# A change to a kernel

A Trainium2 kernel in Tile. Each change is traced through the code before it is run; then its result is given, and at the end why.

## The inputs

From the reference program:

~~~python
D_MODEL = 1024
BATCH = 1
SEQ = 2048
DEPTH = 1
GRID_W = 64
CTX_LEN = 256
D_MIX = D_MODEL
EPS = 1e-6
A_GROUPS = 4
A_WIDTH = D_MIX // 2
A_GROUP_DIM = A_WIDTH // A_GROUPS
CHUNK_A = 128
ROWS_PER_CHUNK = CHUNK_A // GRID_W
B_HEADS = 4
B_WIDTH = D_MIX - A_WIDTH
B_DV = B_WIDTH // B_HEADS
B_DK = B_DV // 2
B_KEY_WIDTH = B_HEADS * B_DK
GATE_RANK = 16
GATE_TAU = 16.0
CHUNK_B = 64
N_GROUPS = 8
EXPERTS_PER_GROUP = 8
N_EXPERTS = N_GROUPS * EXPERTS_PER_GROUP
TOP_K = 2
D_EXPERT = D_MODEL // 2
MOE_BLOCK = 128
OFF_AU = 0
OFF_AV = OFF_AU + A_WIDTH
OFF_BQ = OFF_AV + A_WIDTH
OFF_BR = OFF_BQ + B_KEY_WIDTH
OFF_BK = OFF_BR + B_WIDTH
OFF_BV = OFF_BK + B_KEY_WIDTH
OFF_BG = OFF_BV + B_WIDTH
D_IN = OFF_BG + 2 * GATE_RANK
kernel_name = 'hymba_gmlp_gla_hmoe_dit'
_drawn_inputs = setup_inputs
def setup_inputs(seed: int = 0) -> dict:
    key = jax.random.key(seed)
    ks = jax.random.split(key, 32)
    L, D = DEPTH, D_MODEL
    nrm = lambda k, shape, s: jax.random.normal(k, shape, jnp.float32) * s
    return {
        'x': nrm(ks[0], (BATCH, SEQ, D), 1.0),
        'c': nrm(ks[1], (BATCH, D), 1.0),
        'ctx': nrm(ks[2], (BATCH, CTX_LEN, D), 1.0),
        'c_ctx': nrm(ks[3], (D,), 1.0),
        'w_mod': nrm(ks[4], (L, D, 6 * D), 0.5 * D ** -0.5),
        'b_mod': nrm(ks[5], (L, 6 * D), 0.01),
        'g_norm1': 1.0 + nrm(ks[6], (L, D), 0.01),
        'w_in': nrm(ks[7], (L, D, D_IN), D ** -0.5),
        'ln_v_g': 1.0 + nrm(ks[8], (L, A_WIDTH), 0.01),
        'ln_v_b': nrm(ks[9], (L, A_WIDTH), 0.01),
        'w_sp': nrm(ks[10], (L, A_GROUPS, CHUNK_A, CHUNK_A), CHUNK_A ** -0.5),
        'b_sp': 1.0 + nrm(ks[11], (L, A_GROUPS, CHUNK_A), 0.01),
        'w_gate_up': nrm(ks[12], (L, 2, GATE_RANK, B_KEY_WIDTH), GATE_RANK ** -0.5),
        'b_gate': nrm(ks[13], (L, 2, B_KEY_WIDTH), 0.01),
        'g_gla': 1.0 + nrm(ks[14], (L, B_WIDTH), 0.01),
        'w_out': nrm(ks[15], (L, D_MIX, D), D_MIX ** -0.5),
        'g_norm2': 1.0 + nrm(ks[16], (L, D), 0.01),
        'w_router_g': nrm(ks[17], (L, D, N_GROUPS), D ** -0.5),
        'b_router_g': nrm(ks[18], (L, N_GROUPS), 0.01),
        'w_router_e': nrm(ks[19], (L, D, N_EXPERTS), D ** -0.5),
        'b_router_e': nrm(ks[20], (L, N_EXPERTS), 0.01),
        'w1': nrm(ks[21], (L, N_EXPERTS, D, D_EXPERT), D ** -0.5),
        'w3': nrm(ks[22], (L, N_EXPERTS, D, D_EXPERT), D ** -0.5),
        'w2': nrm(ks[23], (L, N_EXPERTS, D_EXPERT, D), D_EXPERT ** -0.5),
        'g_final': 1.0 + nrm(ks[24], (D,), 0.01),
    }
def setup_inputs(seed=0):
    import zlib
    import numpy as np
    out = dict(_drawn_inputs(seed))
    spreads = {}
    factors = {'ctx': 6.405,
     'c_ctx': 8.0,
     'b_mod': 4.192,
     'g_norm1': 8.0,
     'ln_v_g': 8.0,
     'ln_v_b': 8.0,
     'b_sp': 8.0,
     'b_gate': 8.0,
     'g_gla': 8.0,
     'g_norm2': 8.0,
     'b_router_g': 8.0,
     'b_router_e': 25.258,
     'g_final': 31.505}
    for name, (base, spread) in spreads.items():
        noise = np.random.default_rng([zlib.crc32(name.encode()), seed]).standard_normal(out[name].shape)
        drawn = base * np.exp(spread * noise) if base else spread * noise
        out[name] = __import__('jax').numpy.asarray(drawn.astype(out[name].dtype))
    for name, factor in factors.items():
        out[name] = (out[name] * factor).astype(out[name].dtype)
    return out
~~~

## The kernel

This version passes the check below. Parts that the changes do not touch are left out, as marked.

~~~python
from contextlib import ExitStack
import concourse.bass as bass
import concourse.tile as tile
from concourse import mybir
from concourse._compat import with_exitstack
F32 = mybir.dt.float32
F32R = mybir.dt.float32r
BF = mybir.dt.bfloat16
I32 = mybir.dt.int32
U32 = mybir.dt.uint32
AF = mybir.ActivationFunctionType
OP = mybir.AluOpType
AX = mybir.AxisListType
P = 128
S, D, LC = 2048, 1024, 256
KD = D // P
NT, NCT = S // P, LC // P
NP, NCP = NT // 2, NCT // 2
H, DK, DV, CB = 4, 64, 128, 64
G, NE, EG, F = 8, 64, 8, 512
KF = F // P
EPS = 1e-6
RS_C = 2.0 ** -65.56
@with_exitstack
def kernel_body(ctx: ExitStack, tc: tile.TileContext, a: dict, out: bass.AP):
    nc = tc.nc
    vec, act, pool, pe, sp = nc.vector, nc.scalar, nc.gpsimd, nc.tensor, nc.sync
    ctx.enter_context(tc.manual_schedule())
    const = ctx.enter_context(tc.tile_pool(name="const", bufs=1))
    dram = ctx.enter_context(tc.tile_pool(name="dram", bufs=1, space=bass.MemoryType.DRAM))
    ps1 = ExitStack()
    psp = ps1.enter_context(tc.tile_pool(name="ps", bufs=1, space=bass.MemoryType.PSUM))
    wa = ctx.enter_context(tc.tile_pool(name="wa", bufs=14))
    wb = ctx.enter_context(tc.tile_pool(name="wb", bufs=16))
    p1s = ExitStack()
    p1k = p1s.enter_context(tc.tile_pool(name="p1k", bufs=1))
    p1x = p1s.enter_context(tc.tile_pool(name="p1x", bufs=4))
    NB = {"tp": 2, "mm": 4, "aux": 2}
    def pt(tag, shape, name):
        return psp.tile(list(shape), F32, name=name, tag=tag, bufs=NB[tag])
    def dt(name, shape):
        return dram.tile(list(shape), F32, name=name)
# ... lines 43 to 46 left out
    mxD = dt("mxD", [NT, P, KD, P])
# ... lines 48 to 51 left out
    def rsqrt(sm, dst, src, scale, n):
        x = sm.tile([P, n], F32, name="rs_x", tag=f"rs_x{n}", bufs=2)
        t = sm.tile([P, n], F32, name="rs_t", tag=f"rs_t{n}", bufs=2)
        vec.tensor_scalar(x, src, scale, EPS, op0=OP.mult, op1=OP.add)
        vec.tensor_scalar(t.bitcast(I32), x.bitcast(I32), 1, 0x7FFFFFFF,
                          op0=OP.logical_shift_right, op1=OP.bitwise_xor)
        vec.tensor_scalar(dst, t, RS_C, None, op0=OP.mult)
        for _ in range(3):
            vec.scalar_tensor_tensor(t, dst, -0.5, dst, op0=OP.mult, op1=OP.mult)
            vec.tensor_tensor(t, t, x, op=OP.mult)
            vec.scalar_tensor_tensor(dst, t, 1.5, dst, op0=OP.add, op1=OP.mult)
    def split_w(raw, hi, lo):
        act.activation(hi, raw, AF.Copy)
        vec.tensor_tensor(lo, raw, hi.bitcast(F32), op=OP.subtract)
    def mm3(o, lh, ll, wh, wl, start, stop):
        pe.matmul(o, lh, wh, start=start, stop=False)
        pe.matmul(o, lh, wl, start=False, stop=False)
        pe.matmul(o, ll, wh, start=False, stop=stop)
    def wraw(stg, src, n, per, cols, tag="x", bufs=2):
        out_ = []
        for k0 in range(0, n, per):
            m = min(per, n - k0)
            raw = stg.tile([P, m, cols], F32, name="raw", tag=tag, bufs=bufs)
            sp.dma_start(out=raw, in_=src[:, k0:k0 + m])
            out_.append(raw)
        return out_
    def wsplit1(raw, wp, hs, ls):
        m, cols = raw.shape[1], raw.shape[2]
        hi = wp.tile([P, m, cols], F32R, name="hi", tag="w")
        lo = wp.tile([P, m, cols], F32R, name="lo", tag="w")
        split_w(raw, hi, lo)
        hs += [hi[:, i] for i in range(m)]
        ls += [lo[:, i] for i in range(m)]
    def cload(name, shape, src=None, dt=F32, p=const):
        t = p.tile(list(shape), dt, name=name)
        sp.dma_start(out=t, in_=a[name] if src is None else src)
        return t
    es = ExitStack()
    wk = es.enter_context(tc.tile_pool(name="p1a", bufs=1))
    XT = {}
    def xload(pr):
        isc = pr < 0
        XT[pr] = []
        for t in range(2):
            x = wk.tile([P, D], F32, name="x", tag="x", bufs=2)
            r0 = (2 * (pr + NCP if isc else pr) + t) * P
            sp.dma_start(out=x, in_=(a["ctx"] if isc else a["x"])[r0:r0 + P])
            XT[pr].append(x)
    cs = cload("cs", [P, KD, 2])
    sig = const.tile([P, KD, 2], F32, name="sig")
    act.activation(sig, cs, AF.Silu)
    aT = const.tile([P, KD, 2], F32, name="aT")
    shT = const.tile([P, KD, 2], F32, name="shT")
    mrow = wa.tile([2, 2, 512], F32, name="mrow0", tag="w"), wa.tile([2, 2, 512], F32, name="mrow1", tag="w")
    bmod = wa.tile([2, D], F32, name="bmod0", tag="w"), wa.tile([2, D], F32, name="bmod1", tag="w")
    mtile = [wb.tile([P, D], F32, name="wt", tag="w") for _ in range(2 * KD)]
# ... lines 108 to 110 left out
        sp.dma_start(out=mtile[i], in_=a["w_modA"][i // KD, i % KD])
# ... lines 112 to 115 left out
    sp.dma_start(out=bmod[1], in_=a["b_mod"][:, D:2 * D].to_broadcast([2, D]))
# ... lines 117 to 120 left out
    trs = wk.tile([P, 4, P], F32R, name="trs")
# ... lines 122 to 124 left out
    wuw = wk.tile([98, H, 2, DK], F32, name="wuw", tag="la")
# ... lines 126 to 130 left out
        sp.dma_start(out=wuw[96:98, :, d, :],
                     in_=a["b_gate"][d:d + 1].rearrange("r (h k) -> r h k", h=H).to_broadcast([2, H, DK]))
    wuw = wuw.rearrange("r h d k -> r (h d k)")
    wup = wk.tile([98, 512], F32R, name="wup")
    wuh = wk.tile([98, 512], F32R, name="wuh", tag="lah")
    isb = wk.tile([98, 2], F32, name="isb")
# ... lines 137 to 140 left out
    dec = p1k.tile([P, 2 * (NT + NCT), H], F32, name="dec")
    qh, ql, rh, rl = [], [], [], []
    kgh, kgl, vh, vl, uh, ul, ah, al = ([] for _ in range(8))
    zgT = [wk.tile([98, P], F32R, name=f"zgT{i}") for i in range(2)]
    for z in zgT:
        vec.memset(z[96:98].bitcast(F32), 1.0)
    sf = [wk.tile([64, 512], F32, name=f"sf{i}") for i in range(2)]
    vec.memset(sf[0], 0.0)
    tt = wk.tile([P, 4, P], F32, name="tt")
    wsp = wk.tile([P, 4, P], F32, name="wsp")
    lng = wk.tile([P, 4], F32, name="lng")
    nsf = 0
    SSQ = {}
    def xsq(pr):
        ss = SSQ[pr] = wk.tile([P, 2], F32, name="ss", tag="ss")
        for t in range(2):
            sq = wk.tile([P, D], BF, name="sq", tag="ke")
            act.activation(sq, XT[pr][t], AF.Square, accum_out=ss[:, t:t + 1])
    def xnorm(pr):
        rs = wk.tile([P, 2], F32, name="rs", tag="rs")
        rsqrt(wk, rs, SSQ[pr], 1.0 / D, 2)
        for t in range(2):
            vec.tensor_scalar(XT[pr][t], XT[pr][t], rs[:, t:t + 1], None, op0=OP.mult)
    XH, XL = {}, {}
    def xhl_new(pr, g):
        for X, n in ((XH, "xh"), (XL, "xl")):
            if g == 0:
                X[pr] = []
            X[pr].append(p1x.tile([P, 2, 256], F32R, name=n, tag=n))
        return XH[pr][-1], XL[pr][-1]
    def xtr(pr, g):
# ... lines 172 to 178 left out
        xf = wk.tile([P, 2, 256], F32, name="xf", tag="xf", bufs=2)
# ... lines 180 to 184 left out
        vec.tensor_tensor(xl, xf, xh.bitcast(F32), op=OP.subtract)
        if not isc:
            pool.dma_start(out=xD[pr, :, 2 * g:2 * g + 2], in_=xf)
    LHL = {}
    KG, PV, KZ, VV, LA, PB, PR, KDt, KE = ({} for _ in range(9))
    def lhs(pr, t, k):
        ts = slice(t * P, (t + 1) * P)
        return XH[pr][k // 2][:, k % 2, ts], XL[pr][k // 2][:, k % 2, ts]
    def kv_mm(pr, t, k0, k1):
        ti = 2 * pr + t
# ... lines 195 to 201 left out
        if k1 == KD:
            kz = KZ[ti] = wk.tile([P, 352], F32, name="kz", tag="kz", bufs=2)
            act.activation(kz[:, 0:288], KG[ti], AF.Copy)
            zh = wk.tile([P, 32], F32R, name="zh", tag="zh")
# ... lines 206 to 208 left out
            VV[ti] = wk.tile([P, 512], F32, name="vv", tag="vv", bufs=2)
# ... lines 210 to 212 left out
    def zg_t(ti):
        pz = pt("tp", [96, P], "pz")
        pe.transpose(pz, KZ[ti][:, 256:352], ident)
        vec.tensor_copy(zgT[ti % 2][0:96], pz)
    def lg_mm(ti):
        lg = pt("aux", [P, 512], "lg")
        pe.matmul(lg, zgT[ti % 2], wup, start=True, stop=True)
        LA[ti] = wk.tile([P, 512], F32, name="la", tag="la")
        e1 = wk.tile([P, 512], F32, name="e1", tag="e1")
        act.activation(e1, lg, AF.Abs)
        act.activation(e1, e1, AF.Exp, scale=-1.0)
        act.activation(e1, e1, AF.Ln, bias=1.0)
        vec.scalar_tensor_tensor(LA[ti], lg, 0.0, e1, op0=OP.min, op1=OP.subtract)
        LHL[ti] = [wk.tile([P, 512], F32R, name=n, tag=n) for n in ("lah", "lal")]
        split_w(LA[ti], *LHL[ti])
    def pb_mm(ti):
# ... lines 229 to 232 left out
        def sums(ps, tri):
            for d in range(2):
                for i in range(2):
                    pe.matmul(ps[:, d], tri[d], lav[i][:, d], start=i == 0, stop=i == 1)
# ... lines 237 to 245 left out
        if not isc:
            en = wk.tile([P, 2, H, DK], F32, name="en", tag="e1")
            act.activation(en, pb, AF.Exp, scale=-1.0)
            KE[ti] = wk.tile([P, H, 2, DK], F32, name="ke", tag="ke")
            for d in range(2):
                vec.tensor_tensor(KE[ti][:, :, d], kk, en[:, d], op=OP.mult)
        er = wk.tile([P, 2, H, DK], F32, name="er", tag="er")
        act.activation(er, pr_, AF.Exp)
        KDt[ti] = wk.tile([P, H, 2, DK], F32, name="kd", tag="kd")
        for d in range(2):
            vec.tensor_tensor(KDt[ti][:, :, d], kk, er[:, d], op=OP.mult)
        if not isc:
            eb = wk.tile([P, 512], F32, name="eb", tag="lal")
# ... lines 259 to 261 left out
    def pk_tr(ti):
        pk = pt("tp", [P, 512], "pk")
        for h in range(H):
            pe.transpose(pk[:, h * P:(h + 1) * P], KE[ti][:, h].rearrange("p d k -> p (d k)"), ident)
        kt = wk.tile([P, 512], F32, name="kt", tag="er")
        vec.tensor_copy(kt, pk)
        pool.dma_start(out=kveD[ti, :, 0:512], in_=kt)
    def pkv_mm(ti):
        nonlocal nsf
        ci = 2 * (ti + NCT)
        for c in range(2):
# ... lines 273 to 282 left out
            kb = wk.tile([P, 512], F32, name="kb", tag="kb", bufs=2)
# ... lines 284 to 289 left out
    sc = [p1k.tile([P, 512], F32, name=f"sc{i}") for i in range(2)]
    pool.memset(sc[0][64:128], 0.0)
    nsb = 0
    def back(ci, tag="kbb"):
        nonlocal nsb
        s0, s1 = sc[nsb % len(sc)], sc[(nsb + 1) % len(sc)]
        nsb += 1
        kb = wk.tile([P, 512], F32, name="kbb", tag=tag, bufs=2)
        sp.dma_start(out=kb[64:128], in_=kvbD[ci])
        for h in range(H):
            hs = slice(h * P, (h + 1) * P)
            pool.tensor_scalar(s1[64:128, hs], s0[64:128, hs], dec[64:128, ci, h:h + 1], None, op0=OP.mult)
        pool.tensor_tensor(s1[64:128], s1[64:128], kb[64:128], op=OP.add)
    T = NT - 1
    PU, PAV, GU, GA = {}, {}, {}, {}
    def u_mm(pr, cp, i):
        if i == 0:
            PU[pr, cp] = pt("mm", [P, 2, 256], "pu")
        cs_ = slice((2 * cp + i) * P, (2 * cp + i + 1) * P)
        for k in range(KD):
            mm3(PU[pr, cp][:, i], uh[k][:, cs_], ul[k][:, cs_], XH[pr][k // 2][:, k % 2], XL[pr][k // 2][:, k % 2],
                k == 0, k == KD - 1)
    def u_gelu(pr, cp):
        GU[cp] = wk.tile([P, 2, 256], F32, name="gu", tag="gu", bufs=2)
        act.activation(GU[cp], PU[pr, cp], AF.Gelu_apprx_tanh)
    def av_mm(pr, t, k0, k1):
        if k0 == 0:
            PAV[t] = pt("mm", [P, 512], "pav")
        for k in range(k0, k1):
            lh, ll = lhs(pr, t, k)
            mm3(PAV[t], lh, ll, ah[k], al[k], k == 0, k == KD - 1)
    def av_ln(t):
        ga = GA[t] = wk.tile([P, 4, P], F32, name="ga", tag="ga", bufs=2)
        act.activation(ga, PAV[t], AF.Gelu_apprx_tanh)
        st = wk.tile([P, 4, 6], F32, name="st", tag="st")
        mv = wk.tile([P, 4, 2], F32, name="mv", tag="mv")
# ... lines 326 to 329 left out
        rs = wk.tile([P, 4], F32, name="rs4", tag="rs4")
# ... lines 331 to 333 left out
    def psx_mm(pr, t):
        ti, ga = 2 * pr + t, GA[t]
        ts = slice(t * P, (t + 1) * P)
        psx = pt("aux", [P, 4, P], "psx")
        for g in range(4):
            pe.matmul(psx[:, g], ga[:, g], wsp[:, g], start=True, stop=True)
        if ti < T:
            mf = wk.tile([P, 4, P], F32, name="mf", tag="mf")
        else:
            mf = wb.tile([P, 4, P], F32, name="mf", tag="w")
        for g in range(4):
            vec.scalar_tensor_tensor(mf[:, g], psx[:, g], lng[:, g:g + 1], tt[:, g], op0=OP.mult, op1=OP.add)
        for cp in range(2):
            vec.tensor_tensor(mf[:, 2 * cp:2 * cp + 2], mf[:, 2 * cp:2 * cp + 2], GU[cp][:, :, ts], op=OP.mult)
        (pool if ti < T else act).dma_start(out=mxD[ti, :, 0:4], in_=mf)
    act.preload_act_table_set("natural_log_exp_and_others")
    xsq(-1)
    pm = {}
    for half in range(2):
        for j in range(2):
            pm[j] = pt("mm", [P, 512], "pm")
        for k in range(KD):
            for j in range(2):
                pe.matmul(pm[j][0:2], sig[:, k], mtile[half * KD + k][:, j * 512:(j + 1) * 512],
                          start=k == 0, stop=k == KD - 1)
        for j in range(2):
            vec.tensor_tensor(mrow[half][:, j], pm[j][0:2], bmod[half][:, j * 512:(j + 1) * 512], op=OP.add)
        if half == 0:
            xnorm(-1)
            for i in range(2):
                wsplit1(raw_kg[i], wa, kgh, kgl)
    pmt = pt("aux", [P, 16, 2], "pmt")
    for c in range(16):
        pe.transpose(pmt[:, c], mrow[c // 8][:, (c // 4) % 2, (c % 4) * P:(c % 4 + 1) * P], ident[0:2, 0:2])
    wsplit1(raw_kg[2], wa, kgh, kgl)
    vec.tensor_copy(shT, pmt[:, 0:KD])
    vec.scalar_tensor_tensor(aT, pmt[:, KD:], 1.0, g1T[:, :, None].to_broadcast([P, KD, 2]), op0=OP.add, op1=OP.mult)
    for g in range(4):
        wsplit1(raw_v[g], wa, vh, vl)
        xtr(-1, g)
    pool.tensor_copy(wup[0:64], wuw[0:64])
    pool.tensor_copy(wuh, wuw)
    pool.tensor_tensor(wuw[64:98], wuw[64:98], wuh[64:98].bitcast(F32), op=OP.subtract)
    pool.tensor_scalar(wuw[64:98], wuw[64:98], isb[64:98, 1:2], None, op0=OP.mult)
    vec.scalar_tensor_tensor(wup[64:98], wuh[64:98].bitcast(F32), isb[64:98, 0:1], wuw[64:98], op0=OP.mult, op1=OP.add)
    xload(0)
    raw_ua = []
    def ua_load(i):
        src, k = (a["w_u"], i) if i < KD else (a["w_av"], i - KD)
        raw = wk.tile([P, 512], F32, name="raw", tag="gu" if i % 4 < 2 else "ga", bufs=2)
        sp.dma_start(out=raw, in_=src[:, k])
        raw_ua.append(raw)
    def ua_split(i):
        hs, ls = (uh, ul) if i < 4 else (ah, al)
        hi = wb.tile([P, 2, 512], F32R, name="hi", tag="w")
        lo = wb.tile([P, 2, 512], F32R, name="lo", tag="w")
        for j in range(2):
            split_w(raw_ua[2 * i + j], hi[:, j], lo[:, j])
            hs.append(hi[:, j])
            ls.append(lo[:, j])
    lnb = wk.tile([P, 512], F32, name="lnb", tag="er")
    bsp = wk.tile([1, 512], F32, name="bsp", tag="mf")
    sp.dma_start(out=wsp, in_=a["w_spT"])
    sp.dma_start(out=lng, in_=a["lngT"])
    sp.dma_start(out=lnb, in_=a["ln_v_b"].to_broadcast([P, 512]))
    sp.dma_start(out=bsp, in_=a["b_sp"])
# ... lines 400 to 411 left out
    kv_mm(-1, 1, 4, KD)
    ptt = pt("aux", [P, 4, P], "ptt")
    for g in range(4):
        pe.matmul(ptt[:, g], lnb[:, g * P:(g + 1) * P], wsp[:, g], start=True, stop=False)
# ... lines 416 to 430 left out
    for pr in range(NP):
# ... lines 432 to 434 left out
        if pr:
            psx_mm(pr - 1, 0)
        else:
            pkv_mm(-1)
        kv_mm(pr, 1, 0, 2)
# ... lines 440 to 446 left out
        if nx:
            xsq(pr + 1)
        else:
            raw_q = wraw(wk, a["w_q"], KD, 4, 256)
            raw_r = wraw(wk, a["w_r"], KD, 2, 512)
# ... lines 452 to 454 left out
        if nx:
            xnorm(pr + 1)
        else:
            for raw in raw_q:
                wsplit1(raw, wa, qh, ql)
        u_mm(pr, 0, 1)
        lg_mm(t1)
        u_mm(pr, 1, 0)
        pk_tr(t0)
        pkv_mm(t0)
        if not nx:
            for raw in raw_r[0:2]:
                wsplit1(raw, wa, rh, rl)
        u_mm(pr, 1, 1)
        pb_mm(t1)
        if not nx:
            for raw in raw_r[2:4]:
                wsplit1(raw, wa, rh, rl)
        u_gelu(pr, 0)
        u_gelu(pr, 1)
        if not nx:
            break
        for g in range(4):
# ... lines 478 to 498 left out
    QP, RP, KVE, SS = {}, {}, {}, {T: [None, None]}
    def c_s0(ti, c):
        SS[ti][c] = sc[nsb % len(sc)]
        sp.dma_start(out=SS[ti][c][0:64], in_=sD[2 * ti + c])
    def c_kv(ti):
        if ti == T:
            KVE[ti] = [wb.tile([P, 512], F32, name=f"kve{i}", tag="w") for i in range(3)]
        else:
            KVE[ti] = [wk.tile([P, 512], F32, name=f"kve{i}", tag=f"kve{i}", bufs=2) for i in range(3)]
        for i in (2, 0, 1):
            sp.dma_start(out=KVE[ti][i], in_=kveD[ti, :, i * 512:(i + 1) * 512])
    def q_mm(ti):
        QP[ti] = pt("mm", [P, 256], "pq")
        for k in range(KD):
            mm3(QP[ti], *lhs(ti // 2, ti % 2, k), qh[k], ql[k], k == 0, k == KD - 1)
    def r_mm(ti, k0, k1):
        if k0 == 0:
            RP[ti] = pt("mm", [P, 512], "prr")
        for k in range(k0, k1):
            mm3(RP[ti], *lhs(ti // 2, ti % 2, k), rh[k], rl[k], k == 0, k == KD - 1)
    q_mm(T)
    psx_mm(NP - 1, 0)
# ... lines 521 to 533 left out
    W, WT = {}, []
    NW, NR = 25, 28
    def wload(n):
        for m in range(len(W), min(n, len(seq))):
            if m < NR:
                WT.append((wa if m < 14 else wb if m < NW else wk).tile([P, D], F32, name=f"we{m}", tag="w" if m < NW else f"we{m}"))
            e, k = seq[m]
            W[e, k] = WT[m % NR]
            sp.dma_start(out=W[e, k], in_=a["w_e"][e, :, k * D:(k + 1) * D])
    es = ExitStack()
    wk = es.enter_context(tc.tile_pool(name="p1c", bufs=1))
    atf = wk.tile([P, H, P], F32, name="atf")
    atb = wk.tile([P, H, P], F32, name="atb")
    pool.memset(atf, 0.0)
    pool.memset(atb, 0.0)
    sc += [wk.tile([P, 512], F32, name=f"sc{i}") for i in range(2, 5)]
    nsb = 1
    back(2 * (T + NCT))
    QE, QT, AT, SR, PO, BO, XF = ({} for _ in range(7))
    def c_x(pr):
        XF[pr] = []
        for i in range(2):
            xf = wk.tile([P, 4, 256], F32, name="xfc", tag="x", bufs=2)
            sp.dma_start(out=xf, in_=xD[pr, :, 4 * i:4 * i + 4])
            XF[pr].append(xf)
    def c_split(pr, g):
        split_w(XF[pr][g // 2][:, 2 * (g % 2):2 * (g % 2) + 2], *xhl_new(pr, g))
    def c_st(ti):
        SS[ti] = [None, None]
        for c in (1, 0):
            c_s0(ti, c)
            if 2 * ti + c:
                back(2 * (ti + NCT) + c)
    def c_q(ti):
        pq = QP[ti]
        qe = QE[ti] = wk.tile([P, H, 2, DK], F32, name="qe", tag="qe")
        ebv = KVE[ti][2].rearrange("p (d h k) -> p d h k", d=2, h=H)
        for d in range(2):
            vec.scalar_tensor_tensor(qe[:, :, d], pq.rearrange("p (h k) -> p h k", h=H), DK ** -0.5, ebv[:, d],
                                     op0=OP.mult, op1=OP.mult)
    def c_r(ti):
        SR[ti] = wk.tile([P, 512], F32, name="sr", tag="sr", bufs=2)
        act.activation(SR[ti], RP[ti], AF.Silu)
    def c_qt(ti):
        pqt = pt("tp", [P, H, P], "pqt")
        for h in range(H):
            pe.transpose(pqt[:, h], QE[ti][:, h].rearrange("p d k -> p (d k)"), ident)
        QT[ti] = wk.tile([P, H, P], F32, name="qt", tag="qt", bufs=2)
        act.activation(QT[ti], pqt, AF.Copy)
    def c_att(ti):
        kt = KVE[ti][0].rearrange("p (h j) -> p h j", h=H)
        qt = QT[ti]
        paf = pt("aux", [P, H, P], "paf")
        pab = pt("aux", [P, H, P], "pab")
        for h in range(H):
            pe.matmul(paf[:, h], kt[0:64, h], qt[0:64, h], start=True, stop=True)
        for h in range(H):
            pe.matmul(pab[:, h], kt[64:128, h], qt[64:128, h], start=True, stop=True)
        vec.copy_predicated(atf, msk[:, 0:1].to_broadcast([P, H, P]), paf)
        vec.copy_predicated(atb, msk[:, 1:2].to_broadcast([P, H, P]), pab)
        AT[ti] = wk.tile([P, H, P], F32, name="at", tag="at")
        vec.tensor_tensor(AT[ti], atf, atb, op=OP.add)
    def c_o(ti):
        po = PO[ti] = pt("aux", [P, H, P], "po")
        qt = QT[ti]
        for h in range(H):
            hs = slice(h * P, (h + 1) * P)
            pe.matmul(po[:, h], AT[ti][:, h], KVE[ti][1][:, hs], start=True, stop=False, skip_group_check=True)
            for c in range(2):
                pe.matmul(po[64 * c:64 * c + 64, h], qt[:, h, 64 * c:64 * c + 64], SS[ti][c][:, hs],
                          start=False, stop=True, skip_group_check=True)
        ss = wk.tile([P, H], F32, name="ss4", tag="ss4")
        jk = wk.tile([P, H, P], BF, name="jk", tag="jk")
        for h in range(H):
            act.activation(jk[:, h], po[:, h], AF.Square, accum_out=ss[:, h:h + 1])
        rs = wk.tile([P, H], F32, name="rs4c", tag="rs4c")
        rsqrt(wk, rs, ss, 1.0 / DV, H)
        bo = BO[ti] = wk.tile([P, H, P], F32, name="bo", tag="bo")
# ... lines 612 to 614 left out
    def c_bt(ti):
        pbt = pt("tp", [P, H, P], "pbt")
        for h in range(H):
            pe.transpose(pbt[:, h], BO[ti][:, h], ident)
        mf = wk.tile([P, H, P], F32, name="mfc", tag="mfc")
        for h in range(H):
            act.activation(mf[:, h], pbt[:, h], AF.Copy, scale=ggl[:, h:h + 1])
        act.dma_start(out=mxD[ti, :, 4:8], in_=mf)
    MW, RO = {}, {}
    def mod2_load(i):
        for k in range(2 * i, 2 * i + 2):
            wt = MW[k // KD, k % KD] = wb.tile([P, D], F32, name="wt2", tag="w")
            sp.dma_start(out=wt, in_=a["w_modB"][k // KD, k % KD])
    macc = None
    g1b = wk.tile([P, D], F32, name="g1b")
    def mod2(i):
        nonlocal macc
        grp, k0 = i // 4, (i % 4) * 2
        if k0 == 0:
            macc = wk.tile([P, D], F32, name="macc", tag="macc")
            vec.memset(macc, 0.0)
            sp.dma_start(out=macc[0:1], in_=a["b_mod"][:, (2 + grp) * D:(3 + grp) * D])
        for k in range(k0, k0 + 2):
            wt = MW.pop((grp, k))
            vec.scalar_tensor_tensor(macc, wt, sig[:, k, 0:1], macc, op0=OP.mult, op1=OP.add)
    def mod2_mm(i):
        grp, k0 = i // 4, (i % 4) * 2
        if k0 == 6:
            bct = g1b if grp == 0 else wa.tile([P, D], F32, name="bct", tag="w")
            if grp == 2:
                gn2 = wb.tile([P, D], F32, name="gn2", tag="w")
                sp.dma_start(out=gn2, in_=a["g_norm2"].to_broadcast([P, D]))
            for j in range(2):
                c = slice(j * 512, (j + 1) * 512)
                pm = pt("mm", [P, 512], "pm2")
                pe.matmul(pm, ones, macc[:, c], start=True, stop=True)
                if grp == 2:
                    vec.scalar_tensor_tensor(bct[:, c], pm, 1.0, gn2[:, c], op0=OP.add, op1=OP.mult)
                else:
                    vec.tensor_copy(bct[:, c], pm)
            if grp:
                pool.dma_start(out=bcD[grp:grp + 1], in_=bct[0:1])
    oh_, ol_ = [], []
    def wo_load(k):
        RO[k] = wa.tile([P, D], F32, name="rawo", tag="w")
        sp.dma_start(out=RO[k], in_=a["w_o"][:, k])
        pool.tensor_tensor(RO[k], RO[k], g1b, op=OP.mult)
    def wo(k):
        raw = RO.pop(k)
        hi = wb.tile([P, D], F32R, name="hi", tag="w")
        lo = wb.tile([P, D], F32R, name="lo", tag="w")
        split_w(raw, hi, lo)
        oh_.append(hi)
        ol_.append(lo)
    ggl = cload("gglT", [P, H], p=wk)
    msk = cload("msk", [P, 2, P], dt=I32, p=wk)
    mod2_load(0)
    c_q(T)
    r_mm(T - 1, 0, 4)
    c_r(T)
    c_qt(T)
# ... lines 676 to 678 left out
    for it in range(NT):
        ti = T - it
        n = ti - 1
        if ti % 2 and n > 0:
            c_x(ti // 2 - 1)
        if n >= 0:
            if it:
                q_mm(n)
            c_q(n)
        c_o(ti)
        if n >= 0:
            if it:
                r_mm(n, 0, 4)
            c_qt(n)
            for g in range(2):
                if n > 0 and n % 2 == 0:
                    c_split(n // 2 - 1, g)
            r_mm(n, 4, KD)
            c_r(n)
            for g in range(2, 4):
                if n > 0 and n % 2 == 0:
                    c_split(n // 2 - 1, g)
        if n >= 1:
            c_kv(n - 1)
            c_st(n - 1)
        c_bt(ti)
        if n >= 0:
            c_att(n)
        if it:
            mod2_mm(it - 1)
        mod2(it)
        if it + 1 < NT:
            mod2_load(it + 1)
        if it >= 8:
            wo(it - 8)
        if 7 <= it < NT - 1:
            wo_load(it - 7)
    mod2_mm(T)
    MX = {}
    mf = wk.tile([P, KD, P], F32, name="mfd", tag="x", bufs=2)
    sp.dma_start(out=mf, in_=mxD[T])
    MX[T] = [wa.tile([P, KD, P], F32R, name=f"mx{i}", tag="w") for i in range(2)]
    split_w(mf, *MX[T])
    es.close()
    p1s.close()
    coh = const.tile([P, NE], F32, name="coh")
    vec.memset(coh, 0.0)
    es = ExitStack()
    wk = es.enter_context(tc.tile_pool(name="p1d", bufs=1))
    bc = [wk.tile([P, D], F32, name=f"bc{i}") for i in range(2)]
    wr = wk.tile([P, KD, G + NE], F32, name="wr")
    br = wk.tile([P, G + NE], F32, name="br")
    iota = wk.tile([P, NE], F32, name="iota")
    XR, HH, HN, HT = ({} for _ in range(4))
    def d_load(ti):
        mf = wk.tile([P, KD, P], F32, name="mfd", tag="x", bufs=2)
        sp.dma_start(out=mf, in_=mxD[ti])
        mh = wk.tile([P, KD, P], F32R, name="mhd", tag="mhd", bufs=2)
        ml = wk.tile([P, KD, P], F32R, name="mld", tag="mld", bufs=2)
        act.activation(mh, mf, AF.Copy)
        pool.tensor_tensor(ml, mf, mh.bitcast(F32), op=OP.subtract)
        MX[ti] = mh, ml
    def d_x(ti):
        x = XR[ti] = wk.tile([P, D], F32, name="xd", tag="xd", bufs=2)
        sp.dma_start(out=x, in_=a["x"][ti * P:(ti + 1) * P])
    for i in range(2):
        sp.dma_start(out=bc[i], in_=bcD[1 + i:2 + i].to_broadcast([P, D]))
    sh2b, a2b = bc
    pos = wk.tile([P, 2 * P], F32, name="pos")
    pool.iota(pos, pattern=[[1, 2 * P]], base=0, channel_multiplier=0, allow_small_or_imprecise_dtypes=True)
    tok1 = wk.tile([P, NT], F32, name="tok1")
    pool.iota(tok1, pattern=[[P, NT]], base=1, channel_multiplier=1, allow_small_or_imprecise_dtypes=True)
    off = wk.tile([P, 1], F32, name="off")
    vec.tensor_scalar(off, tok1[:, 0:1], float(S), None, op0=OP.add)
    slots = pt("mm", [P, 2, 2, NE], "slots")
    vec.memset(slots, 0.0)
    sp.dma_start(out=wr, in_=a["w_r72"])
    sp.dma_start(out=iota, in_=a["iota"])
    sp.dma_start(out=br, in_=a["b_r72"].to_broadcast([P, G + NE]))
    ti_f = wk.tile([P, 512, 2], F32, name="ti_f", tag="hn")
    pool.iota(ti_f[:, :, 0].rearrange("p (a b) -> p a b", b=P), pattern=[[0, 4], [1, P]], base=S,
              channel_multiplier=0, allow_small_or_imprecise_dtypes=True)
    pool.memset(ti_f[:, :, 1], 0.0)
    for i in range(2):
        pool.dma_start(out=tabD.rearrange("(p i r) c -> i p (r c)", p=P, i=2)[i],
                       in_=ti_f.rearrange("p r c -> p (r c)"))
    tok = wk.tile([P, NT], F32, name="tok")
    pool.iota(tok, pattern=[[P, NT]], base=0, channel_multiplier=1, allow_small_or_imprecise_dtypes=True)
    PM = {}
    def d_mix(ti, j, k0=0, k1=KD):
        mh, ml = MX[ti]
        if j == 0 and k0 == 0:
            HH[ti] = wk.tile([P, D], F32, name="hd", tag="hd", bufs=2)
        c = slice(j * 512, (j + 1) * 512)
        if k0 == 0:
            PM[ti, j] = pt("mm", [P, 512], "pmx")
        pm = PM[ti, j]
        for k in range(k0, k1):
            mm3(pm, mh[:, k], ml[:, k], oh_[k][:, c], ol_[k][:, c], k == 0, k == KD - 1)
        if k1 == KD:
            vec.tensor_tensor(HH[ti][:, c], pm, XR[ti][:, c], op=OP.add)
    def d_norm(ti):
        h = HH[ti]
        pool.dma_start(out=accD[ti * P:(ti + 1) * P], in_=h)
        ss = wk.tile([P, 1], F32, name="ssd", tag="ssd")
        act.activation(XR[ti], h, AF.Square, accum_out=ss)
        rs = wk.tile([P, 1], F32, name="rsd", tag="rsd")
        rsqrt(wk, rs, ss, 1.0 / D, 1)
        hn = HN[ti] = wk.tile([P, D], F32, name="hn", tag="hn")
        vec.scalar_tensor_tensor(hn, h, rs, a2b, op0=OP.mult, op1=OP.mult)
        (pool if ti else vec).tensor_tensor(hn, hn, sh2b, op=OP.add)
        pool.dma_start(out=hnD[ti * P:(ti + 1) * P], in_=hn)
    def d_tr(ti):
        ht = HT[ti] = wk.tile([P, KD, P], F32, name="ht", tag="ht")
        for q in range(2):
            tp = pt("tp", [P, 4, P], "tpd")
            for i in range(4):
                c = 4 * q + i
                pe.transpose(tp[:, i], HN[ti][:, c * P:(c + 1) * P], ident)
            act.activation(ht[:, 4 * q:4 * q + 4], tp, AF.Copy)
    RT = {}
    sm = lambda n, w=1, dt=F32: wk.tile([P, w], dt, name=n, tag=n)
    PL = {}
    def d_logit(ti):
        pl = PL[ti] = pt("aux", [P, G + NE], "pl")
        for k in range(KD):
            pe.matmul(pl, HT[ti][:, k], wr[:, k], start=k == 0, stop=k == KD - 1)
    def d_route(ti):
        L = wk.tile([P, G + NE], F32, name="L", tag="L")
        vec.tensor_tensor(L, PL[ti], br, op=OP.add)
        gm, gi, gif = sm("gm", 8), sm("gi", 8, U32), sm("gif")
        vec.max(gm, L[:, 0:8])
# ... lines 811 to 813 left out
        og, mk = sm("og", 8), wk.tile([P, G, EG], F32, name="mk", tag="mk")
# ... lines 815 to 819 left out
        le = sm("le", 8)
        vec.tensor_reduce(le, mk.rearrange("p g e -> p e g"), axis=AX.X, op=OP.add)
        m1, i1, f = sm("m1", 8), sm("i1", 8, U32), sm("f", 2)
        vec.max(m1, le)
# ... lines 824 to 826 left out
        vec.tensor_scalar(o1, iota[:, 0:8], f[:, 0:1], None, op0=OP.is_equal)
        vec.scalar_tensor_tensor(le2, o1, -3.0e38, le, op0=OP.mult, op1=OP.add)
        m2, i2 = sm("m2", 8), sm("i2", 8, U32)
        vec.max(m2, le2)
# ... lines 831 to 834 left out
        act.activation(e2, df, AF.Exp)
        vec.scalar_tensor_tensor(ef, gif.to_broadcast([P, 2]), 8.0, f, op0=OP.mult, op1=OP.add)
        oh = wk.tile([P, 2, NE], F32, name="oh", tag="oh")
        vec.tensor_tensor(oh, iota[:, None, :].to_broadcast([P, 2, NE]), ef[:, :, None].to_broadcast([P, 2, NE]),
                          op=OP.is_equal)
        ot = wk.tile([P, NE], F32, name="ot", tag="ot")
        vec.tensor_tensor(ot, oh[:, 0], oh[:, 1], op=OP.add)
        RT[ti] = e2, se, ot, oh, ef
    def d_rank(ti):
        e2, se, ot, oh, ef = RT[ti]
        dn = sm("dn")
        prk = pt("aux", [P, NE], "prk")
        pe.matmul(prk, low, ot, start=True, stop=False)
        pe.matmul(prk, ones, coh, start=False, stop=True)
        pair = const.tile([P, 2, 2], F32, name="pair", tag="pair", bufs=3)
        pool.tensor_copy(pair[:, :, 0], tok[:, ti:ti + 1].to_broadcast([P, 2]))
        what = wk.tile([P, 2, 2, NE], F32, name="what", tag="what")
        act.activation(what[:, :, 0], oh, AF.Copy, scale=tok1[:, ti:ti + 1])
        vec.scalar_tensor_tensor(dn, e2, 1.0, se, op0=OP.add, op1=OP.mult)
        vec.reciprocal(pair[:, 0, 1:2], dn)
        vec.tensor_tensor(pair[:, 1, 1:2], pair[:, 0, 1:2], e2, op=OP.mult)
        for i in range(2):
            act.activation(what[:, i, 1], oh[:, i], AF.Copy, scale=pair[:, i, 1:2])
        rk, at = sm("rk", 2), wk.tile([P, 2, 2 * P], F32, name="at", tag="at")
        ri = const.tile([P, 2], I32, name="ri", tag="ri", bufs=3)
        prod = wk.tile([P, 2, NE], F32, name="prod", tag="prod")
        vec.tensor_tensor(prod, oh, prk[:, None, :].to_broadcast([P, 2, NE]), op=OP.mult)
        vec.tensor_tensor(coh, coh, ot, op=OP.add)
        vec.tensor_reduce(rk, prod, axis=AX.X, op=OP.add)
        for i in range(2):
            vec.tensor_scalar(at[:, i], pos, rk[:, i:i + 1], None, op0=OP.is_equal)
        vec.scalar_tensor_tensor(ri, ef, float(S), rk, op0=OP.mult, op1=OP.add)
        SC[ti], TB[ti] = (ri, pair), (at, what)
    def d_tab(ti):
        at, what = TB[ti]
        for i in range(2):
            for b in range(2):
                pe.matmul(slots[:, b].rearrange("p i e -> p (i e)"), at[:, i, b * P:(b + 1) * P],
                          what[:, i].rearrange("p i e -> p (i e)"), start=False,
                          stop=ti == 0 and i == 1 and b == 1, skip_group_check=True)
    def d_scat(ti):
        ri, pair = SC[ti]
        for i in range(2):
            pool.indirect_dma_start(out=tabD, out_offset=bass.IndirectOffsetOnAxis(ap=ri[:, i:i + 1], axis=0),
                                    in_=pair[:, i], in_offset=None)
    SC, TB = {}, {}
    TRK = 5
    for it in range(NT):
        ti = T - it
        d_x(ti)
        if it + 1 < NT:
            d_load(ti - 1)
        if 4 <= it < 11:
            wload(2 * (it - 3))
        d_mix(ti, 0)
        if it >= 3:
            d_rank(ti + 3)
            d_scat(ti + 3)
        if it >= 2:
            d_logit(ti + 2)
            d_route(ti + 2)
        d_mix(ti, 1)
        if it >= 3:
            d_tab(ti + 3)
        if it:
            d_tr(ti + 1)
        d_norm(ti)
    xgr = [wb.tile([P, D], F32R, name=f"xg{i}", tag="w") for i in range(3)]
    xqr = [wb.tile([P, D], F32R, name="xq0", tag="w")]
    for x in xgr + xqr:
        pool.memset(x.bitcast(F32), 0.0)
    y2 = wb.tile([P, D], F32, name="y2", tag="w")
# ... lines 907 to 920 left out
    idx = const.tile([P, NB2], I32, name="idx")
    gate = const.tile([P, NB2], F32, name="gate")
    none = wk.tile([P, 2, NE], F32, name="none")
    vec.tensor_scalar(none, slots[:, :, 0], 0.0, off, op0=OP.is_equal, op1=OP.mult)
    vec.scalar_tensor_tensor(idx.rearrange("p (b e) -> p b e", b=2), slots[:, :, 0], -1.0, none, op0=OP.add, op1=OP.add)
    vec.tensor_copy(gate.rearrange("p (b e) -> p b e", b=2), slots[:, :, 1])
    es.close()
    nblk = const.tile([1, NE], I32, name="nblk")
    which = const.tile([1, NE + 1], I32, name="which")
    ps1.close()
    es = ExitStack()
    psp = es.enter_context(tc.tile_pool(name="pse", bufs=2, space=bass.MemoryType.PSUM))
    wk = es.enter_context(tc.tile_pool(name="moe", bufs=1))
    g2b = wk.tile([P, D], F32, name="g2b")
    col = lambda t, e: t[:, e:e + 1]
    def gath(x, ix):
        pool.indirect_dma_start(out=x, out_offset=None, in_=hnD,
                                in_offset=bass.IndirectOffsetOnAxis(ap=ix, axis=0),
                                bounds_check=S - 1, oob_is_err=False)
    xqr.append(wk.tile([P, D], F32R, name="xq1"))
# ... lines 941 to 947 left out
    sp.dma_start(out=g2b, in_=bcD[3:4].to_broadcast([P, D]))
    pc = psp.tile([P, NE], F32, name="pc", tag="th")
    pe.matmul(pc, ones, coh, start=True, stop=True)
    ci_ = wk.tile([1, NE], I32, name="ci_")
    vec.tensor_scalar(ci_, pc[0:1], float(P - 1), None, op0=OP.add)
    vec.tensor_scalar(nblk, ci_, 7, None, op0=OP.logical_shift_right)
    mor = wk.tile([1, NE + 2], F32, name="mor", tag="sh2")
    pair = wk.tile([1, NE + 1], F32, name="pair", tag="she")
    vec.memset(mor, 0.0)
    vec.tensor_scalar(mor[:, 1:NE + 1], pc[0:1], float(P), None, op0=OP.is_gt)
    vec.scalar_tensor_tensor(pair, mor[:, 1:], -2.0, mor[:, 0:NE + 1], op0=OP.mult, op1=OP.mult)
    vec.scalar_tensor_tensor(pair, mor[:, 0:NE + 1], 3.0, pair, op0=OP.mult, op1=OP.add)
    vec.tensor_tensor(which, pair, mor[:, 1:], op=OP.add)
    BOUND = "a count of at most S rows over blocks of P"
    xhl = [wk.tile([P, KD, P], F32R, name=n) for n in ("xhe", "xle")]
    def xprep(x, hl):
        xh, xl = hl
        tp = [psp.tile([P, 4, P], F32, name="tpe", tag="tpe") for _ in range(2)]
        for c in range(KD):
            pe.transpose(tp[c // 4][:, c % 4], x[:, c * P:(c + 1) * P], ident)
        for q in range(2):
            qs = slice(4 * q, 4 * q + 4)
            act.activation(xh[:, qs], tp[q], AF.Copy)
            vec.tensor_tensor(xl[:, qs], tp[q], xh[:, qs].bitcast(F32), op=OP.subtract)
        return hl
    def wsplit(raw, i, u, bufs):
        wh = wk.tile([P, 512], F32R, name="whe", tag="whe" + u, bufs=bufs)
        wl = wk.tile([P, 512], F32R, name="wle", tag="wle" + u, bufs=bufs)
        split_w(raw[:, i * 512:(i + 1) * 512], wh, wl)
        return wh, wl
    def splits(seq, n, split):
        pos = {v: i for i, v in enumerate(seq)}
        done, m = {}, 0
        def get(*v, n=n):
            nonlocal m
            if n == 0:
                return done[v]
            while m < min(pos[v] + n, len(seq)):
                done[seq[m]] = split(*seq[m])
                m += 1
            return done.pop(v) if n > 1 else None
        get.split = lambda: m // 2
        get.drop = done.pop
        return get
    LA, LX, LH, MID = 6, 3, 4, 2
    half = lambda l: [(e, k, i) for e, k in l for i in range(2)]
    ahead = splits(half(seq), LA, lambda e, k, i: wsplit(W[e, k], i, "", LA))
    def again(e, k0, k1):
        return splits(half([(e, k) for k in range(k0, k1)]), LX, lambda e, k, i: wsplit(W[e, k], i, "2", LX))
    def reload(e, k, i):
        wh = wk.tile([P, 512], F32R, name="whe", tag="whe2", bufs=LX)
        wl = wk.tile([P, 512], F32R, name="wle", tag="wle2", bufs=LX)
        raw = y2[:, F:]
        pool.dma_start(out=raw, in_=a["w_e"][e, :, k * D + i * 512:k * D + (i + 1) * 512])
        split_w(raw, wh, wl)
        return wh, wl
    def mm1(e, xx, ws=ahead, th=None):
        xh, xl = xx
        pa = [psp.tile([P, F], F32, name="pa", tag="pa") for _ in range(2)]
        for k in range(KD):
            if k == 2 and th is not None:
                hsplit(th, hx)
            for i in range(2):
                mm3(pa[i], xh[:, k], xl[:, k], *ws(e, k, i), k == 0, k == KD - 1)
        return pa
    def glu(pa, sh=None):
        if sh is None:
            sh = wk.tile([P, F], F32, name="she", tag="she")
        act.activation(sh, pa[0], AF.Silu)
        vec.tensor_tensor(sh, sh, pa[1], op=OP.mult)
        return sh
    hx = [wk.tile([P, KF, P], F32R, name=n) for n in ("hhe", "hle")]
    def hprep(sh, hx, tag="pa"):
        th = psp.tile([P, KF, P], F32, name="th", tag=tag)
        for i in range(KF):
            pe.transpose(th[:, i], sh[:, i * P:(i + 1) * P], ident)
        if hx is not None:
            hsplit(th, hx)
        return th
    def hsplit(th, hx):
        hh, hl = hx
        act.activation(hh, th, AF.Copy)
        vec.tensor_tensor(hl, th, hh.bitcast(F32), op=OP.subtract)
    def mm2(e, hx, py, k0, k1, ws=ahead):
        hh, hl = hx
        for k in range(k0, k1):
            for i in range(2):
                mm3(py[i], hh[:, k], hl[:, k], *ws(e, KD + k, i), k == 0, k == KF - 1)
    def pyt(tag="py"):
        return [psp.tile([P, 512], F32, name="py", tag=tag) for _ in range(2)]
    def yevac(py, gt, y=None):
        if y is None:
            y = wk.tile([P, D], F32, name="ye", tag="ye")
        for i in range(2):
            act.activation(y[:, i * 512:(i + 1) * 512], py[i], AF.Copy, scale=gt)
        pool.tensor_tensor(y, y, g2b, op=OP.mult)
        return y
    def scat(y, ix):
        pool.indirect_dma_start(out=accD, out_offset=bass.IndirectOffsetOnAxis(ap=ix, axis=0),
                                in_=y, in_offset=None, bounds_check=S - 1, oob_is_err=False,
                                compute_op=OP.add)
    sh2 = wk.tile([P, F], F32, name="sh2", tag="sh2")
    hx2 = [wk.tile([P, KF, P], F32R, name=n) for n in ("hh2", "hl2")]
    def more(e):
        n = nc.values_load(nblk[0:1, e:e + 1], engines=[mybir.EngineType.Pool], min_val=0, max_val=S // P,
                           skip_runtime_bounds_check_because=BOUND)
        with tc.If(n > 1, preferred_fallthrough_block=False):
            gath(xq[e % 2], col(idx, NE + e))
    def extra1(e, x, ws, sh, mid=None):
        xh, xl = (t.rearrange("p (k n) -> p k n", k=KD) for t in (xgr[e % 3], xqr[e % 2]))
        tp = [psp.tile([P, 4, P], F32, name="tpx", tag="pa") for _ in range(2)]
        for c in range(KD):
            pe.transpose(tp[c // 4][:, c % 4], x[:, c * P:(c + 1) * P], ident)
        for q in range(2):
            ws(e, 0, q, n=1)
            qs = slice(4 * q, 4 * q + 4)
            act.activation(xh[:, qs], tp[q], AF.Copy)
            vec.tensor_tensor(xl[:, qs], tp[q], xh[:, qs].bitcast(F32), op=OP.subtract)
# ... lines 1066 to 1069 left out
    def extra2(e, ws, ix, gt):
        py = pyt("pa")
        mm2(e, hx2, py, 0, KF, ws)
        scat(yevac(py, gt, y2), ix)
    def count(t, e, m):
        return nc.values_load(t[0:1, e:e + 1], min_val=0, max_val=m, skip_runtime_bounds_check_because=BOUND)
    def extras(e, w, mid=lambda: None):
        x = xq[(e + 1) % 2]
        with tc.If(w > 0, preferred_fallthrough_block=False) as some:
# ... lines 1079 to 1081 left out
            if e + 1 < NE:
                with tc.If(w < 3, preferred_fallthrough_block=True) as first:
                    extra1(e + 1, x, again(e + 1, 0, KD), sh2, mid)
                    n = count(nblk, e + 1, S // P)
                    with tc.If(n > 2, preferred_fallthrough_block=False):
                        with tc.For_i(2, n, 1) as i:
                            tb2 = wk.tile([P, 2], F32, name="tb2")
                            pool.dma_start(out=tb2, in_=tabD[bass.ds(i * P + (e + 1) * S, P)])
                            ix2 = wk.tile([P, 1], I32, name="ix2")
                            pool.tensor_copy(ix2, tb2[:, 0:1])
                            gath(x, ix2)
                            rl2 = lambda *v, n=0: None if n else reload(*v)
                            extra1(e + 1, x, rl2, y2[:, 0:F])
                            extra2(e + 1, rl2, ix2, tb2[:, 1:2])
                        hprep(sh2, hx2)
                with first.Else():
                    mid()
            else:
                mid()
        with some.Else():
# ... lines 1102 to 1112 left out
    for e in range(NE):
        if e + 1 < NE:
            sh = glu(mm1(e + 1, xx, th=th))
        else:
            hsplit(th, hx)
        py = pyt()
# ... lines 1119 to 1141 left out
    with tc.tile_pool(name="fin", bufs=1) as wk:
        gf = wk.tile([P, D], F32, name="gf")
        hf = [wk.tile([P, D], F32, name=f"hf{i}") for i in range(NT)]
        for h, ti in zip(hf, range(NT)):
            sp.dma_start(out=h, in_=accD[ti * P:(ti + 1) * P])
            if ti == 1:
                sp.dma_start(out=gf, in_=a["g_final"].to_broadcast([P, D]))
        for g in range(0, NT, 2):
            ss = wk.tile([P, 2], F32, name="ssf", tag="ssf", bufs=2)
            for i in range(2):
                sq = wk.tile([P, D], BF, name="sqf", tag="sqf")
                act.activation(sq, hf[g + i], AF.Square, accum_out=ss[:, i:i + 1])
            rs = wk.tile([P, 2], F32, name="rsf", tag="rsf", bufs=2)
# ... lines 1155 to 1159 left out
def _layout(inp):
    import numpy as np
    A = {k: np.asarray(v) for k, v in inp.items()}
# ... lines 1163 to 1191 left out
    same = j // CB == i // CB
# ... lines 1193 to 1198 left out
    z["iota"] = np.tile(np.arange(NE, dtype=np.float32), (P, 1))
    return {k: np.ascontiguousarray(v) for k, v in z.items()}
def kernel(**inputs):
# ... lines 1202 to 1208 left out
    for name, v in z.items():
        arrays[f"in_{name}_dram"] = v
        aps[name] = nc.dram_tensor(f"in_{name}_dram", v.shape, mybir.dt.from_np(v.dtype), kind="ExternalInput").ap()
    out = nc.dram_tensor("out_0_dram", (S, D), F32, kind="ExternalOutput").ap()
# ... lines 1213 to 1217 left out
~~~

## The check

Each version is built for the chip and then run in the instruction-level simulator with its race detector on. The run must end, and the outputs must be finite and agree with the reference within bounds. A version can fail by a data race, a semaphore race, a deadlock, NaN or inf, wrong values, a read of memory that it has not written, or a refusal by the build. The simulator fills memory that was never written with NaN and refuses most reads of bytes that still belong to an earlier tile. Tile gives a tile its slot at its first write; tiles of one tag take their slots in the order in which the code first writes them, while other ready work may be reordered; a deadlock over slots is found when the kernel is built.

## Change 1, to the kernel above

~~~diff
--- before.py
+++ after.py
@@ -666,6 +666,17 @@
         split_w(raw, hi, lo)
         oh_.append(hi)
         ol_.append(lo)
+    MX, MF, XR, PM = {}, [], {}, {}
+    def d_x(ti, pl=None, tag="xd"):
+        x = XR[ti] = (pl or wk).tile([P, D], F32, name="xd", tag=tag, **({} if pl else {"bufs": 2}))
+        sp.dma_start(out=x, in_=a["x"][ti * P:(ti + 1) * P])
+    def d_mm(ti, j):
+        mh, ml = MX[ti]
+        c = slice(j * 512, (j + 1) * 512)
+        pm = PM[ti, j] = pt("mm", [P, 512], "pmx")
+        for k in range(KD):
+            mm3(pm, mh[:, k], ml[:, k], oh_[k][:, c], ol_[k][:, c], k == 0, k == KD - 1)
+    M2 = [[0], [1], [2], [3], [4], [5, 6], [7], [8], [9, 10], [11], [12], [13, 14], [15], [], [], []]
     ggl = cload("gglT", [P, H], p=wk)
     msk = cload("msk", [P, 2, P], dt=I32, p=wk)
     mod2_load(0)
@@ -701,24 +712,34 @@
         if n >= 1:
             c_kv(n - 1)
             c_st(n - 1)
+        if n < 0:
+            d_mm(T, 0)
+            d_mm(T, 1)
         c_bt(ti)
         if n >= 0:
             c_att(n)
-        if it:
-            mod2_mm(it - 1)
-        mod2(it)
-        if it + 1 < NT:
-            mod2_load(it + 1)
-        if it >= 8:
-            wo(it - 8)
-        if 7 <= it < NT - 1:
-            wo_load(it - 7)
-    mod2_mm(T)
-    MX = {}
-    mf = wk.tile([P, KD, P], F32, name="mfd", tag="x", bufs=2)
-    sp.dma_start(out=mf, in_=mxD[T])
-    MX[T] = [wa.tile([P, KD, P], F32R, name=f"mx{i}", tag="w") for i in range(2)]
-    split_w(mf, *MX[T])
+        for i in M2[it - 1] if it else ():
+            mod2_mm(i)
+        for i in M2[it]:
+            mod2(i)
+        for i in M2[it + 1] if it + 1 < NT else ():
+            mod2_load(i)
+        if 7 <= it < 15:
+            wo(it - 7)
+        if 6 <= it < 14:
+            wo_load(it - 6)
+        if it == NT - 3:
+            for i in range(2):
+                mf = wk.tile([P, KD, P], F32, name="mfd", tag="x", bufs=2)
+                sp.dma_start(out=mf, in_=mxD[T - i])
+                MF.append(mf)
+        if it == NT - 2:
+            for i in range(2):
+                MX[T - i] = [wa.tile([P, KD, P], F32R, name=f"mx{j}", tag="w") for j in range(2)]
+                split_w(MF[i], *MX[T - i])
+                d_x(T - i, wa, "w")
+    for j in range(2):
+        d_mm(T - 1, j)
     es.close()
     p1s.close()
     coh = const.tile([P, NE], F32, name="coh")
@@ -729,7 +750,7 @@
     wr = wk.tile([P, KD, G + NE], F32, name="wr")
     br = wk.tile([P, G + NE], F32, name="br")
     iota = wk.tile([P, NE], F32, name="iota")
-    XR, HH, HN, HT = ({} for _ in range(4))
+    HH, HN, HT = ({} for _ in range(3))
     def d_load(ti):
         mf = wk.tile([P, KD, P], F32, name="mfd", tag="x", bufs=2)
         sp.dma_start(out=mf, in_=mxD[ti])
@@ -738,9 +759,6 @@
         act.activation(mh, mf, AF.Copy)
         pool.tensor_tensor(ml, mf, mh.bitcast(F32), op=OP.subtract)
         MX[ti] = mh, ml
-    def d_x(ti):
-        x = XR[ti] = wk.tile([P, D], F32, name="xd", tag="xd", bufs=2)
-        sp.dma_start(out=x, in_=a["x"][ti * P:(ti + 1) * P])
     for i in range(2):
         sp.dma_start(out=bc[i], in_=bcD[1 + i:2 + i].to_broadcast([P, D]))
     sh2b, a2b = bc
@@ -764,19 +782,13 @@
                        in_=ti_f.rearrange("p r c -> p (r c)"))
     tok = wk.tile([P, NT], F32, name="tok")
     pool.iota(tok, pattern=[[P, NT]], base=0, channel_multiplier=1, allow_small_or_imprecise_dtypes=True)
-    PM = {}
-    def d_mix(ti, j, k0=0, k1=KD):
-        mh, ml = MX[ti]
-        if j == 0 and k0 == 0:
+    def d_mix(ti, j):
+        if j == 0:
             HH[ti] = wk.tile([P, D], F32, name="hd", tag="hd", bufs=2)
         c = slice(j * 512, (j + 1) * 512)
-        if k0 == 0:
-            PM[ti, j] = pt("mm", [P, 512], "pmx")
-        pm = PM[ti, j]
-        for k in range(k0, k1):
-            mm3(pm, mh[:, k], ml[:, k], oh_[k][:, c], ol_[k][:, c], k == 0, k == KD - 1)
-        if k1 == KD:
-            vec.tensor_tensor(HH[ti][:, c], pm, XR[ti][:, c], op=OP.add)
+        if (ti, j) not in PM:
+            d_mm(ti, j)
+        vec.tensor_tensor(HH[ti][:, c], PM[ti, j], XR[ti][:, c], op=OP.add)
     def d_norm(ti):
         h = HH[ti]
         pool.dma_start(out=accD[ti * P:(ti + 1) * P], in_=h)
@@ -881,9 +893,10 @@
     TRK = 5
     for it in range(NT):
         ti = T - it
-        d_x(ti)
-        if it + 1 < NT:
-            d_load(ti - 1)
+        if it > 1:
+            d_x(ti)
+        if ti > 1:
+            d_load(ti - 2)
         if 4 <= it < 11:
             wload(2 * (it - 3))
         d_mix(ti, 0)
~~~

### Trace

1. Hunks in order.
 - Hunk 1 adds `MX, MF, XR, PM`, `d_x` (pool and tag selectable), `d_mm` (a PSUM tile of tag "mm" plus 24 matmuls) and the table `M2`.
 - Hunk 2 issues `d_mm(T, 0)` and `d_mm(T, 1)` at it=15. It regroups the mod2 work by `M2`, moves `wo`/`wo_load` one trip earlier, and loads `mxD[15]`, `mxD[14]` at it=13 into tag "x". At it=14 it splits them into four `wa` tiles and loads two x tiles into `wa`. After the loop it issues `d_mm(T - 1, 0)` and `d_mm(T - 1, 1)`.
 - Hunks 3 and 4 drop the second `XR` and the second `d_x`.
 - Hunk 5 makes `d_mix` reuse `PM` where it is present.
 - Hunk 6 skips `d_x` for it 0 and 1 and loads `d_load(ti - 2)`, with "mhd"/"mld" still at bufs=2.

2. mod2 order. `M2` gives mod2(3) at it=3, (7) at 6, (11) at 9, (15) at 12, and `mod2_mm` follows one trip later. Group starts are mod2(4) at it=4, (8) at 7, (12) at 10. In each of those trips `mod2_mm(3)`, `(7)`, `(11)` stands before the call that rebinds `macc`. The pairs [5,6], [9,10], [13,14] stay within one group. All 16 indices appear once, and the table has 16 rows, so `M2[it + 1]` up to it=14 is in range.

3. Is `g1b` complete before `wo_load(0)`? `mod2_mm(3)` writes it at it=4; `wo_load(0)` reads it at it=6. Yes, with two trips to spare.

4. `wb`, 16 slots. At it=10, weights 0 to 2 hold 6, `mod2_load(13)` and `(14)` hold 4, and `wo(3)` adds 2, giving 12, plus `gn2` and the just consumed `MW` tiles, whose readers are earlier in the code. At it=11: 8 + 2, then `wo(4)` makes 12. At it=12 `mod2(15)` consumes its two; `wo(5)` leaves 12, then 14 at it=13 and 16 at it=14. `mod2_load(15)` was at it=11, so nothing asks for a seventeenth.

5. `wa`, 14 slots. `w_q` gives 2 raws, so 4 tiles; `w_r` gives 4 raws, so 8 tiles: 12 held until `q_mm(0)` and `r_mm(0, 4, KD)` at it=14. Up to it=13 two slots serve `RO` and `bct`. In it=13, `bct` of group 3 is written and read out by `mod2_mm(15)`, then `wo(6)` frees `RO[6]`, then `RO[7]` is written. At it=14 four MX tiles and two x tiles, 6 in all, are first written after `r_mm(0, 4, KD)` in the code, so the 12 slots are coming free from earlier readers. In phase d the first `wload` is at it=4, after `d_norm(T-1)` has last touched `XR[14]`. No shortage.

6. Tag "x", two buffers. The last `c_x(0)` is at ti=3 (it=12), and `c_split(0, g)` with n=2 reads it in the same trip. The two `mfd` tiles at it=13 follow those readers. `mxD[15]` and `mxD[14]` had their upper halves written by `c_bt` at it=0 and it=1; their lower halves come from `psx_mm`, before the loop for T (`psx_mm(NP - 1, 0)` is printed, the call for t=1 is among the left-out lines). Tile tracks these DRAM tiles. `split_w` reads [128, 8, 128] f32 in SBUF and writes the same shape: legal on ScalarE and VectorE.

7. PE operands of `d_mm(T, j)` at it=15: `oh_`, `ol_` have 8 entries after `wo(7)` at it=14, and `MX[15]` was split at it=14. Each group writes its own PSUM tile of 512 f32, one full bank, with `start` at k=0, so the accumulation agrees with the Trainium skill's PSUM page, where `first_mm` clears only its own bank.

8. PSUM slots of "mm": `NB = {"tp": 2, "mm": 4, "aux": 2}`, 8 banks in all, the whole PSUM. At it=14, `QP[0]` is read by `c_q(0)` and `RP[0]` by `c_r(0)`, so all four "mm" slots become free. `mod2_mm` makes none at it=14 or 15 (`M2[13]`, `M2[14]` are empty). Then the first writes go:
 - `PM[15,0]`, `PM[15,1]` at it=15: slots 1 and 2.
 - `PM[14,0]`, `PM[14,1]` after the loop: slots 3 and 4.
 No reader of these four stands before phase d.

9. What is the next first write on that tag? In the phase d setup: `slots = pt("mm", [P, 2, 2, NE], "slots")` and `vec.memset(slots, 0.0)`. It is the fifth live "mm" tile. Before the change no `PM` tile existed at this point, so `slots` took a free bank; now all four belong to `PM`. `es.close()` and `p1s.close()` close SBUF pools only; `psp` belongs to `ps1`, closed much later.

10. Who frees a bank? The only reader of `PM[15,0]` is `vec.tensor_tensor(HH[ti][:, c], PM[ti, j], XR[ti][:, c], op=OP.add)` in `d_mix(15, 0)`, inside the phase d loop, after the memset and on the same engine, VectorE. The memset waits for that read, while the read stands behind the memset in VectorE's strict FIFO queue. The kernel enters `tc.manual_schedule()`, whose name suggests the written order is kept. That closes a cycle of two VectorE instructions.

11. Could reordering save it? If the build moved the ready `d_mix(15, 0)` add ahead of the blocked memset, its inputs `XR[15]` and `PM[15,0]` would exist and `HH[15]` would find a free "hd" slot, so the cycle would dissolve. How `manual_schedule` treats this is not printed, and this is the one way out. `slots` would then hold one bank until `gate` is copied, leaving three for `PM`, as before.

12. `d_load` depth. "mhd" has two buffers: `d_load(13)` at it=0, `d_load(12)` at it=1, `d_load(11)` at it=2, while `MX[13]` is first read in `d_mix(13, 0)` after that third load. So `act.activation(mh, mf, AF.Copy)` waits for PE matmuls later in the code. Across engines: PE at it=2 needs `HT[15]` for `d_logit(15)`, copied by ScalarE at it=1, and "mm" banks freed by VectorE adds; neither waits for the blocked ScalarE copy. From it=3, `d_rank`'s PE work reads `ot` and `coh`, both VectorE results. With separate engine queues this resolves; with one global order it would be a second slot deadlock.

13. The changed x load: `d_x` for it=0 and 1 is skipped, and `XR[15]`, `XR[14]` come from `wa` at it=14, with the same rows `a["x"][ti * P:(ti + 1) * P]`. `wk` in `d_x` is looked up at the call, so later calls use the p1d pool.

14. Weighing. Values, shapes, SBUF slots and DRAM order hold. The first fault met is five live tiles on a tag with four banks, with the releasing VectorE read written after the waiting VectorE memset; the two-ahead `d_load` comes second and only on a stricter order. The forecast is a slot deadlock found at build, with some doubt left for a scheduler that lets the add overtake the memset.

Verdict before the run: it deadlocks (chance of passing: 12 in 100).

### Result

The version deadlocked.

~~~text
DeadlockException: Deadlock detected!
Tile slots_8332 (needed by I-8333, InstMemset from kernel.py::772) is waiting for a slot of tag 'mm' of pool 'ps' (bufs=4); all of that tag's slots are held by pmx_8200, pmx_8225, pmx_8261, pmx_8286.
Tile mfd_8570 (needed by I-8571, InstDMACopy from kernel.py::756) is waiting for a slot of tag 'x' of pool 'p1d' (bufs=2); all of that tag's slots are held by mfd_8375, mfd_8421.
If the tiles on a line above must be live at the same time, raise bufs= for their tag or give some of them another tag.
  line 1226, in kernel: with _tile.TileContext(nc) as tc:
~~~

## Trying a fix

Steps 9 and 10 found it: slots_8332 is the fifth live tile of tag 'mm' (bufs=4), and the four pmx tiles are read only after its memset. One of them needs another bank, and "aux" has one free here. The line for mfd_8570 looks like a follow-on.

~~~diff
--- before.py
+++ after.py
@@ -671,8 +671,8 @@
         x = XR[ti] = (pl or wk).tile([P, D], F32, name="xd", tag=tag, **({} if pl else {"bufs": 2}))
         sp.dma_start(out=x, in_=a["x"][ti * P:(ti + 1) * P])
-    def d_mm(ti, j):
+    def d_mm(ti, j, tag="mm"):
         mh, ml = MX[ti]
         c = slice(j * 512, (j + 1) * 512)
-        pm = PM[ti, j] = pt("mm", [P, 512], "pmx")
+        pm = PM[ti, j] = pt(tag, [P, 512], "pmx")
         for k in range(KD):
             mm3(pm, mh[:, k], ml[:, k], oh_[k][:, c], ol_[k][:, c], k == 0, k == KD - 1)
@@ -740,5 +740,5 @@
                 d_x(T - i, wa, "w")
     for j in range(2):
-        d_mm(T - 1, j)
+        d_mm(T - 1, j, "aux" if j else "mm")
     es.close()
     p1s.close()
~~~

Three pmx tiles and slots fill the four "mm" banks. The fourth pmx holds one of two "aux" banks until the add at it=1, before the first pl at it=2 and prk at it=3, and PSUM stays at eight banks. The risk is that the mfd line hides a second cycle in the two-ahead d_load. Each mh copy waits for matmuls of its own trip, which need only earlier trips' reads, so it should resolve. Chance of passing: 80 in 100.

The patched version passed the check.

The run confirms that giving `PM[14, 1]` an "aux" bank ends the deadlock, and that the `mfd` line needed no edit of its own; the patched version was not run on a chip. The patch cures the fault and keeps all four early products and the two-ahead load. "Each mh copy waits for matmuls of its own trip" is too wide: the copies at it=0 and it=1 take fresh "mhd" buffers.

## Why change 1 failed

A tile takes its slot at its first write, as the check states, and it keeps that slot until all its accessors, readers and writers, are done. In the kernel before the change the `pmx` tiles were first written inside the phase d loop, after `slots`, and each was read in its own trip, so the memset always found a bank of "mm" free.

On a chip. The build stops while the instructions are being ordered, so no program exists and nothing reaches a chip.

The trace in hindsight. The forecast was right, and steps 8 to 10 decided it. Step 11 left open whether the build could move the add ahead of the memset; the deadlock settles that it did not.

Step 12 weighed "mhd", while the message's second line names tag 'x', which the step did not examine. The patched version keeps `d_load(ti - 2)` and two buffers for "mhd", "mld" and "x", and it passes. So the two-ahead load makes no deadlock of its own there, and the `mfd` line went away with the first fault. Why `mfd_8375` was still held the message does not show. Step 6 rested on a left-out line for the second `psx_mm` call.

To carry over. When matmuls are moved ahead of a phase and their PSUM tiles stay live until that phase's loop, count the live tiles of the tag at every first write in between. Where such a write finds every bank of the tag held, check that the read that frees a bank does not itself have to come after that write, whether by the order of its engine's queue or by what the read depends on.
